# A change to a kernel

A Trainium2 kernel in raw Bass. Each change is traced through the code before it is run; then its result is given, and at the end why.

## The inputs

From the reference program:

~~~python
D_MODEL = 1024
BATCH = 1
SEQ = 256
DEPTH = 1
MEM_LEN = 256
D_CONV = D_MODEL
CONV_KERNEL = 31
D_SHORT = D_MODEL
SHORT_KERNEL = 3
D_POOL = D_MODEL
POOL_WINDOWS = (2, 4, 8, 16)
N_POOL_GROUPS = 4
POOL_GROUP = D_POOL // N_POOL_GROUPS
N_BRANCHES = 3
D_IN_PROJ = 2 * D_CONV + 3 * D_SHORT + D_POOL + N_BRANCHES * D_MODEL
N_XHEADS = 4
XHEAD_DIM = D_MODEL // N_XHEADS
N_EXPERTS = 32
TOP_K = 4
D_EXPERT = D_MODEL
SWIGLU_LIMIT = 7.0
SWIGLU_ALPHA = 1.702
EXPERT_BLOCK = 128
DEEPNORM_ALPHA = float((2 * DEPTH) ** 0.25)
DEEPNORM_BETA = float((8 * DEPTH) ** -0.25)
LN_EPS = 1e-5
DEPTH_2 = 2
HEAD_DIM = 64
N_SB_HEADS = 8
N_MOBA_HEADS = 8
N_ATT_HEADS = N_SB_HEADS + N_MOBA_HEADS
ATT_W = N_ATT_HEADS * HEAD_DIM
SB_QBLOCK = 128
MOBA_BLOCK = 256
MOBA_TOPK = 3
MOBA_QBLOCK = 32
N_RET_HEADS = 4
RET_DK = D_MODEL // N_RET_HEADS
RET_DV = 2 * RET_DK
RET_QK_W = N_RET_HEADS * RET_DK
RET_V_W = N_RET_HEADS * RET_DV
RET_CHUNK = 128
D_FF = -(-8 * D_MODEL // 768) * 256
def setup_inputs(seed=0):
    out = dict(first_inputs(seed))
    for name, value in second_inputs(seed + 1).items():
        if name != "x":
            out[name + "_2"] = value
    return out
def setup_inputs(seed=0):
    import zlib
    import numpy as np
    out = dict(_drawn_inputs(seed))
    spreads = {}
    factors = {'mem_ln_g': 4.962,
     'mem_ln_b': 2.891,
     'ln_a_b': 4.214,
     'b_a_out': 3.791,
     'b_gu': 8.0,
     'b_down': 8.0,
     'ret_gn_2': 2.883}
    for name, (base, spread) in spreads.items():
        noise = np.random.default_rng([zlib.crc32(name.encode()), seed]).standard_normal(out[name].shape)
        drawn = base * np.exp(spread * noise) if base else spread * noise
        out[name] = __import__('jax').numpy.asarray(drawn.astype(out[name].dtype))
    for name, factor in factors.items():
        out[name] = (out[name] * factor).astype(out[name].dtype)
    return out
~~~

## The kernel

This version passes the check below. Parts that the changes do not touch are left out, as marked.

~~~python
from contextlib import ExitStack
import concourse.bass as bass
import numpy as np
from concourse import mybir
F32 = mybir.dt.float32
F32R = mybir.dt.float32r
I32 = mybir.dt.int32
U32 = mybir.dt.uint32
ALU = mybir.AluOpType
ACT = mybir.ActivationFunctionType
AX_X = mybir.AxisListType.X
P = 128
# ... lines 13 to 63 left out
class Plan:
    def __init__(self):
# ... lines 66 to 70 left out
        self.unit_of = {}
# ... lines 72 to 83 left out
    def block(self, parts, rows=D, token=False):
# ... lines 85 to 107 left out
        for j, g in enumerate(b.groups):
            last = b.units[-1] if token else b.units[-2 + j]
            self.done[g], self.unit_of[g] = last.done - (1 - j if token else 0), last.n
# ... lines 111 to 119 left out
def build_program(nc, a, consts1, consts2, decay, params, rows, out):
    with ExitStack() as ctx:
# ... lines 122 to 183 left out
        plan = Plan()
# ... lines 185 to 306 left out
        def ahead(g):
            u = plan.unit_of[g]
            return min([u + HIGHS - 1] + [stop for stop in plan.stops if stop >= u])
# ... lines 310 to 545 left out
        def _(pe):
# ... lines 547 to 823 left out
            def take_expert(it, ahead=True):
                pe.wait_ge(sem("m_xgT"), it + 1)
                expert_gate_up(it, (0, 1))
                if ahead:
# ... lines 828 to 830 left out
                if ahead:
# ... lines 832 to 1084 left out
        def _(act):
# ... lines 1086 to 1107 left out
            def complete(g):
                if g in plan.unit_of:
                    high_until(ahead(g))
# ... lines 1111 to 1168 left out
            def highs_behind(blocks):
                for b in blocks:
                    for g in b.groups:
                        high_until(ahead(g))
# ... lines 1173 to 1375 left out
            def feed_forward(layer):
# ... lines 1377 to 1380 left out
                for i, b in enumerate(gate_up[layer]):
# ... lines 1382 to 1387 left out
                    if i == 0:
                        high_until(ahead(b.groups[1]))
# ... lines 1390 to 1544 left out
        def _(dve):
# ... lines 1546 to 1552 left out
            def low_until(n):
                while lows[0] <= n:
                    u = plan.units[lows[0]]
                    dve.wait_ge(sem("w_high"), u.n + 1)
                    V.tensor_tensor(low_part(u), raw_part(u), high_part(u).bitcast(F32), ALU.subtract).then_inc(sem("w_low"), 1)
                    lows[0] += 1
# ... lines 1559 to 1561 left out
                    dve.wait_ge(sem("x_high"), first + k + 1)
                    V.tensor_tensor(piece(low, k, pieces), piece(src, k, pieces), piece(high, k, pieces).bitcast(F32),
                                    ALU.subtract).then_inc(sem("x_split"), 1)
            def bcast(b, n):
                return b.rearrange("p (o t) -> p o t", o=1).to_broadcast([P, n, T])
            def norm_centre(n):
                dve.wait_ge(sem("ln_mean"), n.c)
                V.tensor_tensor(n.src, n.src, bcast(bank[4][:, 0:T], DC), ALU.subtract).then_inc(sem("ln_cen"), 1)
                dve.wait_ge(sem("ln_cen"), n.c)
            def norm_finish(n, affine=True):
                dve.wait_ge(sem("ln_std"), n.n)
                link(V.reciprocal(rstd[:, :], rstd[:, :]))
                mid = n.src if n.c else n.dst
                for i, half_chunks in enumerate(halves(mid)):
                    src, m = n.src[:, half_chunks, :], mid[:, half_chunks, :]
                    ins = V.tensor_tensor(m, src, bcast(rstd[:, :], DC // 2), ALU.mult)
                    if affine:
                        link(ins)
                        for c in range(half_chunks.start, half_chunks.stop):
                            if n.b:
                                ins = V.tensor_scalar(n.dst[:, c, :], mid[:, c, :], n.g(c), n.b(c), ALU.mult, ALU.add)
                            else:
                                ins = V.tensor_scalar(n.dst[:, c, :], mid[:, c, :], n.g(c), None, ALU.mult)
                    ins.then_inc(sem("ln_out"), 1)
                dve.wait_ge(sem("ln_out"), 2 * n.n)
            taps = [0, 0]
            def conv_until(n):
                while taps[0] < n:
                    m = taps[0]
                    pair, tap, c = m // (2 * TAPS_A), m % (2 * TAPS_A) // 2, 2 * (m // (2 * TAPS_A)) + m % 2
                    if tap == 0:
                        wait_evac(dve, glu[pair].groups[1])
                        V.tensor_scalar(conv[:, c, :], a_pad[:, c, 0:T], pc("conv_a_w", c), pc("conv_a_b", c), ALU.mult,
                                        ALU.add).then_inc(sem("conv_step"), 1)
                    else:
                        dve.wait_ge(sem("conv_step"), m - 1)
                        V.scalar_tensor_tensor(out=conv[:, c, :], in0=a_pad[:, c, tap:tap + T],
                                               scalar=pc("conv_a_w", tap * DC + c), in1=conv[:, c, :], op0=ALU.mult,
                                               op1=ALU.add).then_inc(sem("conv_step"), 1)
                    taps[0] += 1
            def conv_b_until(n):
                while taps[1] < n:
                    tap, c = taps[1] // DC, taps[1] % DC
                    if tap == 0:
                        wait_evac(dve, cv[c // 2].groups[1])
                        V.tensor_scalar(conv_b[:, c, :], cv_pad[:, c, 0:T], pc("conv_b_w", c), None,
                                        ALU.mult).then_inc(sem("cvb_step"), 1)
                    else:
                        dve.wait_ge(sem("cvb_step"), DC * (tap - 1) + c + 1)
                        V.scalar_tensor_tensor(out=conv_b[:, c, :], in0=cv_pad[:, c, tap:tap + T],
                                               scalar=pc("conv_b_w", tap * DC + c), in1=conv_b[:, c, :], op0=ALU.mult,
                                               op1=ALU.add).then_inc(sem("cvb_step"), 1)
                    taps[1] += 1
            def measure(i, b, src):
                V.bn_stats(stats[:, i, b, :], src[:, i, 512 * b:512 * (b + 1)]).then_inc(sem("measured"), 1)
                measures[0] += 1
            measures = [0]
            spreads, inverses = [0], [0]
            def spread(i):
                dve.wait_ge(sem("measured"), measures[0])
                V.bn_aggr(moments[:, i, :], stats[:, i, :, :].rearrange("p b s -> p (b s)")).then_inc(sem("spread"), 1)
                spreads[0] += 1
            def invert(i):
                inverses[0] += 1
                dve.wait_ge(sem("std"), inverses[0])
                link(V.reciprocal(inv[:, i:i + 1], inv[:, i:i + 1]))
            def normalise(dst, i, src):
                invert(i)
                dve.wait_ge(sem("spread"), spreads[0])
                return V.tensor_scalar(dst[:, i, :], src[:, i, :], moments[:, i, 0:1], inv[:, i:i + 1],
                                       ALU.subtract, ALU.mult)
            def scale_diag(t, i):
                invert(i)
                V.tensor_scalar(t.scale[i], ident, inv[:, i:i + 1], None, ALU.mult).then_inc(sem("tok_ready"), 1)
            def turn_out(t, i):
                g, parts = turned_part(t, i, 1)
                dve.wait_ge(sem("mm_done"), plan.done[g])
                for dst, ps, c in parts:
                    ins = V.tensor_scalar(dst, ps, t.g(c), t.b(c), ALU.mult, ALU.add)
                ins.then_inc(evac[g % BANKS], 1)
# ... lines 1642 to 1648 stand in the diff
                        measure(i, o, x_tok)
                        if o:
                            spread(i)
                            normalise(t.src, i, x_tok).then_inc(sem("tok_ready"), 1)
                turn_out(t, 0)
            def affine(i, src, row, dst, scale=None):
                sl = src[:, i, :]
                g, b = row[:, 0:D], row[:, D:2 * D]
                if scale is None:
                    link(V.tensor_tensor(dst[:, i, :], sl, g, ALU.mult))
                    return V.tensor_tensor(dst[:, i, :], dst[:, i, :], b, ALU.add)
                link(V.scalar_tensor_tensor(out=dst[:, i, :], in0=sl, scalar=scale, in1=g, op0=ALU.mult, op1=ALU.mult))
                return V.scalar_tensor_tensor(out=dst[:, i, :], in0=b, scalar=scale, in1=dst[:, i, :], op0=ALU.mult,
                                              op1=ALU.add)
            V.memset(ones[:, :], 1.0).then_inc(sem("consts_set"), 1)
            V.memset(mean_w[:, :], 1.0 / D).then_inc(sem("consts_set"), 1)
            V.memset(eps[:, 0:1], LN_EPS)
            V.memset(eps[:, 1:2], RMS_EPS)
            V.memset(eps[:, 2:3], GN_EPS).then_inc(sem("consts_set"), 1)
            V.memset(silu_c[:, :], 0.0).then_inc(sem("silu_zero"), 1)
            split_low("x")
            dve.wait_ge(sem("par_in"), 16)
            for i, b in enumerate(glu):
                g = b.groups[1]
                low_until(2 * i + 2)
                wait_evac(dve, b.groups[0])
                dve.wait_ge(sem("mm_done"), plan.done[g])
                for ch in range(2):
                    ins = V.scalar_tensor_tensor(out=a_pad[:, 2 * i + ch, TAPS_A - 1:],
                                                 in0=bank[g % BANKS][:, ch * T:(ch + 1) * T],
                                                 scalar=pc("b_in", 2 * i + ch),
                                                 in1=sg[i % 2][:, ch * T:(ch + 1) * T], op0=ALU.add, op1=ALU.mult)
                ins.then_inc(evac[g % BANKS], 1)
                if i == 0:
                    dve.wait_ge(sem("pads_zero"), 2)
                low_until(2 * i + 3)
                conv_until(13 * (i + 1))
            def gated_by(g, gate, op):
                wait_evac(dve, gate)
                dve.wait_ge(sem("mm_done"), plan.done[g])
                for ch in range(2):
                    ins = op(ch, bank[g % BANKS][:, ch * T:(ch + 1) * T])
                ins.then_inc(evac[g % BANKS], 1)
            def mix_in(name, k, i, j):
                g, gate = branch_out[name, i].groups[j], branch_gate[name, i].groups[j]
                n, c = 4 * k + 2 * i + j, 4 * i + 2 * j
                m = m_sum[:, c:c + 2, :]
                sg_n = half(sg_a[n % 4] if name == "a" else sg[n % 2])
                if name == "c":
                    gated_by(g, gate, lambda ch, ps: V.scalar_tensor_tensor(
                        out=m[:, ch, :], in0=ps, scalar=pc("pool_scale", c + ch), in1=sg_n[:, ch, :], op0=ALU.mult,
                        op1=ALU.mult))
                    dve.wait_ge(evac[g % BANKS], g // BANKS + 1)
                    dve.sem_inc(sem("mixed"), 1)
                    return
                y = half(yb[n % 2])
                dve.wait_ge(sem("mixed"), n - 1)
                if name == "b":
                    wait_evac(dve, gate)
                    dve.wait_ge(sem("mm_done"), plan.done[g])
                    V.tensor_tensor(y, half(bank[g % BANKS][:, :]), sg_n, ALU.mult).then_inc(evac[g % BANKS], 1)
                else:
                    gated_by(g, gate, lambda ch, ps: V.scalar_tensor_tensor(
                        out=y[:, ch, :], in0=ps, scalar=pc("b_a_out", c + ch), in1=sg_n[:, ch, :], op0=ALU.add,
                        op1=ALU.mult))
                wait_evac(dve, g)
                V.tensor_tensor(m, m, y, ALU.add).then_inc(sem("mixed"), 1)
            for i, b in enumerate(cv):
                u0, u1 = units_of(b)
                low_until(u0 + 2)
                conv_until(52 + 7 * (2 * i + 1))
                low_until(u1 + 2)
                gated_by(b.groups[1], b.groups[0], lambda ch, ps: V.scalar_tensor_tensor(
                    out=cv_pad[:, 2 * i + ch, TAPS_B - 1:], in0=ps, scalar=pc("b_in", O_V // P + 2 * i + ch),
                    in1=half(sg[i % 2])[:, ch, :], op0=ALU.add, op1=ALU.mult))
                conv_until(52 + 7 * (2 * i + 2))
            for k, n in enumerate(units_of(*pi)):
                low_until(n + 2)
                conv_b_until(6 * (k + 1))
                conv_until(108 + 2 * (k + 1))
# ... lines 1729 to 2005 left out
                link(V.tensor_tensor(X[:, c:c + 2, :], X[:, c:c + 2, :], bcast(k2("rope_cos", T), 2), ALU.mult))
                wait_evac(dve, g)
                V.tensor_tensor(X[:, c:c + 2, :], X[:, c:c + 2, :], half(rope_t), ALU.add).then_inc(sem("roped"), 1)
                dve.wait_ge(sem("roped"), n + 1)
            def soft_mask(m):
                k = m % 2
                dve.wait_ge(sem("b_s"), m + 1)
                if m >= 2:
                    dve.wait_ge(sem("b_turned"), m - 1)
                V.tensor_copy(soft[k][:, :, P:T], heads2[0][:, :, P:T])
                V.tensor_tensor(diag(soft[k]), diag(heads2[0]), masks("causal"), ALU.add).then_inc(sem("b_masked"), 1)
                dve.wait_ge(sem("b_masked"), m + 1)
                V.tensor_reduce(bmax[k][:, 0:2], soft[k][:, :, 0:P], AX_X, ALU.max)
                link(V.tensor_reduce(bmax[k][:, 2:4], soft[k][:, :, P:P + T], AX_X, ALU.max))
                V.tensor_scalar(bneg[k], bmax[k], -HD ** -0.5, None, ALU.mult).then_inc(sem("b_max"), 1)
            def soft_scale(m):
                k = m % 2
                dve.wait_ge(sem("b_exp"), m + 1)
                link(V.reciprocal(bsum[k], bsum[k]))
                for i in range(2):
                    s = soft[k][:, :, P * i:P + 2 * P * i]
                    r = bsum[k][:, 2 * i:2 * i + 2].rearrange("p (h o) -> p h o", o=1).to_broadcast([P, 2, P + P * i])
                    ins = V.tensor_tensor(s, s, r, ALU.mult)
                ins.then_inc(sem("b_prob"), 1)
            low_until(units_of(av[0])[0])
            dve.wait_ge(sem("c2_in"), 32)
            low_until(units_of(av[0])[1])
            sb_abs(0)
            sb_abs(1)
            low_until(units_of(aq[1])[0])
            sb_abs(2)
            sb_abs(3)
            low_until(units_of(aq[1])[1])
            for p in range(NSB // 2):
                sb_logs(p)
            low_until(units_of(ak[1])[0])
            sb_less(0)
            sb_less(1)
            sb_mask(0)
            sb_mask(1)
            low_until(units_of(ak[1])[1])
            ada_in(12)
            sb_less(2)
            sb_less(3)
            sb_mask(2)
            sb_mask(3)
            low_until(units_of(av[1])[0])
            ada_in(13)
            rope(0)
            rope(1)
            low_until(units_of(av[1])[1])
            ada_in(14)
            rope(2)
            rope(3)
            soft_mask(0)
            ada_in(15)
            soft_mask(1)
            soft_scale(0)
            split_low("attn2", (0,))
            soft_mask(2)
            ada_in(16)
            soft_scale(1)
            soft_mask(3)
            ada_in(17)
            soft_scale(2)
            soft_scale(3)
            for i in range(18, 21):
                ada_in(i)
            split_low("attn2", (1,))
            for i in range(21, 24):
                ada_in(i)
            def gate_diags(n, layer, j, name):
                if name:
                    dve.wait_ge(sem("x_split"), splits[name][0] + splits[name][1])
                if n:
                    dve.wait_ge(sem("gate_mm"), 2 * n)
                for c in range(DC):
                    ins = V.tensor_scalar(gate_diag[:, c * P:(c + 1) * P], ident, mcol(layer, j)(c), None, ALU.mult)
                    if c % 4 == 3:
                        ins.then_inc(sem("gate_diag"), 1)
# ... lines 2086 to 2092 stand in the diff
                        V.tensor_tensor(k, bank[g % BANKS][:, :], gate_row[:, 512 * o:512 * (o + 1)],
                                        ALU.mult).then_inc(evac[g % BANKS], 1)
                        wait_evac(dve, g)
                        x = x_tok[:, i, 512 * o:512 * (o + 1)]
                        V.tensor_tensor(x, x, k, ALU.add).then_inc(sem("resid"), 1)
                        if o:
                            then(i)
            def turn_scaled(t, name):
                def then(i):
                    if i:
                        turn_out(t, 0)
                    scale_diag(t, i)
                    if i:
                        split_low(name, (0,))
                        turn_out(t, 1)
                        split_low(name, (1, 2, 3))
                return then
            def feed_forward(layer):
                low_until(units_of(gate_up[layer][0])[1])
                gate_diags(2 * layer + 1, layer, 5, ("h1", "h3")[layer])
                for i, b in enumerate(gate_up[layer]):
                    g = b.groups[1]
                    low_until(ahead(g))
                    wait_evac(dve, b.groups[0])
                    dve.wait_ge(sem("mm_done"), plan.done[g])
                    V.tensor_tensor(ff_h[i % 2], bank[g % BANKS][:, :], ff_s[i % 2],
                                    ALU.mult).then_inc(evac[g % BANKS], 1)
                    wait_evac(dve, g)
                    high, low = (hidden[k][:, 2 * i:2 * i + 2, :] for k in range(2))
                    link(V.tensor_copy(high, half(ff_h[i % 2])))
                    V.tensor_tensor(low, half(ff_h[i % 2]), high.bitcast(F32),
                                    ALU.subtract).then_inc(sem("ff_hidden"), 1)
                if layer == 0:
                    add_gated(1, down[0], turn_scaled(t_h[2], "h2"))
                else:
                    def finish(i):
                        invert(i)
                        if i == 0:
                            dve.wait_ge(sem("rows_in"), 64)
                        for o in range(2):
                            f = slice(512 * o, 512 * (o + 1))
                            V.scalar_tensor_tensor(out=out_tok[:, i, f], in0=x_tok[:, i, f], scalar=inv[:, i:i + 1],
                                                   in1=row_end[:, f], op0=ALU.mult, op1=ALU.mult).then_inc(sem("out_ready"), 1)
                    add_gated(3, down[1], finish)
            gate_diags(0, 0, 2, "attn2")
            low_until(units_of(ao[0])[1])
            modulation(1)
            add_gated(0, ao, turn_scaled(t_h[1], "h1"))
            feed_forward(0)
            low_until(units_of(rq[0])[1])
            for n_, (X, blocks) in enumerate(((q2, rq), (kk2, rk))):
                low_until(units_of(blocks[-1])[1] + 2)
                wait_evac_all(dve, blocks)
                hv = X.rearrange("p (h s) t -> p h s t", s=2)
                x1, x2 = hv[:, :, 0, :], hv[:, :, 1, :]
                cos, sin = bcast(k2("ret_cos", T), RH), bcast(k2("ret_sin", T), RH)
                link(V.tensor_tensor(rot_t[0], x2, sin, ALU.mult))
                link(V.tensor_tensor(rot_t[1], x1, sin, ALU.mult))
                link(V.tensor_tensor(x1, x1, cos, ALU.mult))
                link(V.tensor_tensor(x2, x2, cos, ALU.mult))
                link(V.tensor_tensor(x1, x1, rot_t[0], ALU.subtract))
                V.tensor_tensor(x2, x2, rot_t[1], ALU.add).then_inc(sem("ret_rot"), 1)
                dve.wait_ge(sem("ret_rot"), n_ + 1)
            low_until(units_of(rv[2])[1])
            def gn_measure(h):
                dve.wait_ge(sem("ret_omm"), h + 1)
                for i in range(TT):
                    ins = V.bn_stats(gn_stats[:, h, i, :], bank[4 + 2 * (h % 2) + i][:, :])
                link(ins)
                for i in range(TT):
                    ins = V.bn_aggr(gn_moments[:, h, i, :], gn_stats[:, h, i, :])
                ins.then_inc(sem("gn_spread"), 1)
            def gn_invert(h):
                dve.wait_ge(sem("gn_std"), h + 1)
                link(V.reciprocal(gn_inv[:, h, :], gn_inv[:, h, :]))
                dve.wait_ge(sem("gn_spread"), h + 1)
                V.scalar_tensor_tensor(out=gn_shift[:, h, :], in0=gn_moments[:, h, :, 0], scalar=-1.0,
                                       in1=gn_inv[:, h, :], op0=ALU.mult, op1=ALU.mult).then_inc(sem("gn_inv"), 1)
            for h in range(RH):
                dve.wait_ge(sem("ret_s"), h + 1)
# ... lines 2173 to 2267 left out
~~~

## The check

Each version is built for the chip and then run in the instruction-level simulator with its race detector on. The run must end, and the outputs must be finite and agree with the reference within bounds. A version can fail by a data race, a semaphore race, a deadlock, NaN or inf, wrong values, a read of memory that it has not written, or a refusal by the build. The simulator fills memory that was never written with NaN and refuses most reads of bytes that still belong to an earlier tile.

## Change 1, to the kernel above

~~~diff
--- before.py
+++ after.py
@@ -1642,7 +1642,7 @@
             def add_tokens(t, blocks, op):
                 for o, b in enumerate(blocks):
                     for i, g in enumerate(b.groups):
-                        low_until(ahead(g))
+                        low_until(ahead(g) - o)
                         dve.wait_ge(sem("mm_done"), plan.done[g])
                         op(x_tok[:, i, 512 * o:512 * (o + 1)], bank[g % BANKS][:, :]).then_inc(evac[g % BANKS], 1)
                         wait_evac(dve, g)
@@ -2086,7 +2086,7 @@
             def add_gated(n, blocks, then):
                 for o, b in enumerate(blocks):
                     for i, g in enumerate(b.groups):
-                        low_until(ahead(g))
+                        low_until(ahead(g) - o)
                         dve.wait_ge(sem("mm_done"), plan.done[g])
                         dve.wait_ge(sem("gate_row"), 2 * n + o + 1)
                         k = gated[i]
~~~

### Trace

1. The diff has two hunks.
 - `add_tokens`: `low_until(ahead(g))` becomes `low_until(ahead(g) - o)`.
 - `add_gated`: the same edit.
 Both change how many weight units DVE has split into a low part (waits `w_high`, increments `w_low`) before it waits `mm_done` for group `g`. No operand, bank, tag or shape changes.

2. The loop `for o, b in enumerate(blocks)` gives o = 0, then 1. At o = 0 the argument is unchanged. At o = 1 it is one unit smaller, for both i = 0 and i = 1.

3. `ahead(g)` takes `u = plan.unit_of[g]` and returns the smallest of `u + HIGHS - 1` and every stop at or after u. For a token block, `last = b.units[-1] if token else ...` makes both groups belong to the block's last unit, with done counts `last.done - 1` and `last.done`. A token group therefore finishes only in the last unit of its block.

4. HIGHS is on an omitted line. The hand-written calls use a lead of two: `low_until(u0 + 2)`, `low_until(u1 + 2)`, `low_until(n + 2)`. This fits HIGHS = 3. With no stop near, o = 1 then asks for u + 2 - 1 = u + 1, which still covers u. The group waited for has its low part, and a shorter lead by itself starves nothing.

5. What if `ahead(g)` is u itself? That happens when u is a stop. The call becomes `low_until(u - 1)`, whose loop `while lows[0] <= n` leaves unit u unsplit unless an earlier call reached it.

6. Is there such a stop? `low_until` indexes `plan.units[lows[0]]` with no bound, so an n past the final unit would raise an index error in the passing code. The final `add_gated(3, down[1], finish)` is the output stage, and its second block appears to hold the final unit L. The old call there was `low_until(ahead(g))` with u = L. For that to build, `ahead` must return L rather than L + 2, so `plan.stops` must contain L. The list itself is not printed, but this bound determines that L is in it, given a lead above zero.

7. Could the o = 0 pass already have covered L?
 - For a block of 1024 rows, `units_of` yields two units. Then u1 = u0 + 2, and the o = 0 call with lead two reaches u1 whenever no stop lies between. `ao` therefore closes: its second last unit is reached at o = 0, or at o = 1 if a later stop gives room.
 - `down` contracts over D_FF = ceil(8192/768) * 256 = 11 * 256 = 2816 rows, which is 22 chunks of 128. This matches `hidden[k][:, 2 * i:2 * i + 2, :]` over eleven blocks. At two units per eight chunks, a unit holds four chunks of a 512-column block. So 22 chunks need about six units.
 - Then u1 = u0 + 6, and o = 0 reaches only u0 + 2 = L - 4.

8. The last trips for `down[1]`: at o = 0, i = 0 and 1, lows reach L - 4. At o = 1, i = 0, `ahead(g)` = L and the call is `low_until(L - 1)`, so lows L - 3 to L - 1 are issued. Next comes `dve.wait_ge(sem("mm_done"), plan.done[g])`, whose count belongs to unit L. The subtraction for L with `.then_inc(sem("w_low"), 1)` has not been queued, and the i = 1 call is again L - 1. Nothing printed after it splits L.

9. PE's wait on `w_low` is on an omitted line. The low part is an operand of the split product and `w_low` is its only printed completion signal, so PE must hold the low product of unit L until `w_low` reaches L + 1. DVE sits at `mm_done`, and the Trainium skill describes its queue as strict FIFO, so nothing later can slip past. PE waits for DVE and DVE waits for PE.

10. Does a race come first? Fewer lows ahead only delay reuse of the low buffers and add no writer. `add_gated(1, down[0], ...)` has units after it, and the same subtraction is harmless there unless its end is itself a stop. `add_tokens` callers are omitted and need not decide anything.

11. Weighing: no value or memory fault precedes the stall. The cycle at unit L does not depend on timing. What remains unseen is the unit size, HIGHS and PE's wait. The forecast is a hang in the final down projection at the latest.

Verdict before the run: it deadlocks (chance of passing: 9 in 100).

### Result

The version deadlocked.

~~~text
DeadlockException: Deadlock detected!
simulate(): machine quiescent with 11 timeline(s) still parked — deadlock:
  The program has branches, so an instruction said to be still to come may never run.
  Core 0: PE is stuck at I-9442 (EventSemaphore, just before kernel.py:597): w_low (Sem139) is 179 and must be >= 180. Everything found on this core that adds to it has run; DVE I-13191 (TensorTensor, kernel.py:1557) is the last in program order.
  Core 0: PL is stuck at I-13231 (EventSemaphore, just after kernel.py:2206): barrier_Pool_Activation_PE_DVE_SP_gather (Sem96) is 0 and must be >= 4. SP I-13228 (Drain, just after kernel.py:542) would add 1, but comes 5 instructions after I-435, where SP is stuck; 3 more instructions would add to it.
  Core 0: SP is stuck at I-435 (DMACopy, kernel.py:542): out_ready (Sem136) is 0 and must be >= 1. DVE I-13201 (TensorScalarPtr, kernel.py:2134) would add 1, but comes 5 instructions after I-13193, where DVE is stuck; 3 more instructions would add to it.
  Core 0: DVE is stuck at I-13193 (EventSemaphore, just before kernel.py:2093): mm_done (Sem125) is 282 and must be >= 283. PE I-9453 (Mat
~~~

## Trying a fix

Step 8 found it: in `add_gated(3, down[1], finish)`, DVE at I-13193 waits for `mm_done` 283 (now 282), while PE at I-9442 needs `w_low` 180 (now 179), the unsplit unit 179. The repair floors the shortened lead at `plan.unit_of[g]`, in `add_tokens` too.

~~~diff
--- before.py
+++ after.py
@@ -1643,5 +1643,5 @@
                 for o, b in enumerate(blocks):
                     for i, g in enumerate(b.groups):
-                        low_until(ahead(g) - o)
+                        low_until(max(ahead(g) - o, plan.unit_of[g]))
                         dve.wait_ge(sem("mm_done"), plan.done[g])
                         op(x_tok[:, i, 512 * o:512 * (o + 1)], bank[g % BANKS][:, :]).then_inc(evac[g % BANKS], 1)
@@ -2087,5 +2087,5 @@
                 for o, b in enumerate(blocks):
                     for i, g in enumerate(b.groups):
-                        low_until(ahead(g) - o)
+                        low_until(max(ahead(g) - o, plan.unit_of[g]))
                         dve.wait_ge(sem("mm_done"), plan.done[g])
                         dve.wait_ge(sem("gate_row"), 2 * n + o + 1)
~~~

With the floor, the call at o = 1 splits unit 179 before DVE waits for `mm_done`, so `w_low` can reach 180. The argument never exceeds the old `ahead(g)`, so no unit is split earlier than in the passing version, and no index passes the end. Away from such stops the lead stays one shorter. The remaining risk is a race in the shifted order that the deadlock hid, which seems small since only DVE subtractions move later. Chance of passing: 93 in 100.

The patched version passed the check.

The run confirms that flooring the lead at the awaited group's own unit ends the deadlock in the simulator; the patched version was not run on a chip. The patch cures the fault. At o = 1 the lead stays one unit shorter, except where `ahead(g)` is already that unit, so only there is the change given up. The hunk in `add_tokens` was not tested alone, and no run shows that it is needed.

## Why change 1 failed

The rule comes from the code and the message: the awaited group's own unit must be split before DVE waits for that group. Before the change `ahead(g)` kept it, since no stop it takes lies below `unit_of[g]`. A chip would hang too (not run): the skill says VectorE's queue is strict FIFO, and the missing increment is in no instruction stream.

The trace in hindsight. The forecast was right, and by the true cause. Steps 5, 6 and 8 decided it.

Step 4 is false in "The hand-written calls use a lead of two": `low_until(2 * i + 2)`, which comes before the wait for unit 2i + 1, uses a lead of one. HIGHS = 3 was therefore a guess.

Step 7's six units per `down` block, and the L - 4 and L - 3 that step 8 takes from it, rest on an omitted unit size. The results do not confirm them; the failing run shows only that no earlier call reached the last unit. Step 9's PE wait was on an omitted line and is settled by the message. The patched version passed with the floor alone, which fits steps 5 and 8.

To carry over. When a look-ahead that feeds another engine is shortened, check every place where it is clamped, the end of the plan included: the bound, or that of an earlier call, must still cover the unit whose result the same engine waits for next.
